# RoPE: a small opening DMA of zeros to the output between the first two loads, with the first row of batch 0 sent early from an fp32 staging row

A Trainium2 kernel in Tile, reviewed for correctness before it was run.

## The reference

~~~python
import numpy as np
def setup_inputs():
    batch, seq_len, num_heads, head_dim = (8, 2048, 16, 64)
    return {'x': np.random.randn(batch, seq_len, num_heads, head_dim).astype(np.float32), 'cos': np.random.randn(seq_len, head_dim // 2).astype(np.float32), 'sin': np.random.randn(seq_len, head_dim // 2).astype(np.float32)}
def reference(x: np.ndarray, cos: np.ndarray, sin: np.ndarray) -> np.ndarray:
    head_dim = x.shape[-1]
    x1 = x[..., :head_dim // 2].copy()
    x2 = x[..., head_dim // 2:].copy()
    cos = cos[None, :, None, :].copy()
    sin = sin[None, :, None, :].copy()
    out1 = x1 * cos - x2 * sin
    out2 = x1 * sin + x2 * cos
    return np.concatenate([out1, out2], axis=-1).astype(np.float32)
import numpy as _np_drawn
_drawn = setup_inputs
def setup_inputs():
    _np_drawn.random.seed(165775339)
    return _drawn()
~~~

## The kernel before

This version passed the check below.

~~~python
from contextlib import ExitStack
import concourse.bass as bass
import concourse.tile as tile
from concourse import bass_utils, mybir
from concourse._compat import with_exitstack
@with_exitstack
def tile_rope_apply_kernel(
    ctx: ExitStack,
    tc: tile.TileContext,
    x: bass.AP,
    cos: bass.AP,
    sin: bass.AP,
    out: bass.AP,
):
    nc = tc.nc
    f16 = mybir.dt.float16
    f32 = mybir.dt.float32
    B, S, H, D = x.shape
    Dh = D // 2
    P = nc.NUM_PARTITIONS
    J = S // P
    NBUF = 5
    const_pool = ctx.enter_context(tc.tile_pool(name="rope_const", bufs=1))
    io_pool = ctx.enter_context(tc.tile_pool(name="rope_io", bufs=NBUF))
    tmp_pool = ctx.enter_context(tc.tile_pool(name="rope_tmp", bufs=1))
    JA = 2
    head = const_pool.tile([P, JA, H, D], f32)
    x0 = x[0].rearrange("(p j) h d -> p j (h d)", j=J)
    sin_f = const_pool.tile([P, J, Dh], f32)
    cos_f = const_pool.tile([P, J, Dh], f32)
    cos_h = const_pool.tile([P, J, Dh], f16)
    sin_h = const_pool.tile([P, J, D], f16)
    nc.sync.dma_start(out=sin_f, in_=sin.rearrange("(p j) d -> p j d", j=J))
    nc.sync.dma_start(
        out=head.rearrange("p j h d -> p (j h d)"),
        in_=x0[:, 0:JA, :].rearrange("p j f -> p (j f)"),
    )
    nc.sync.dma_start(out=cos_f, in_=cos.rearrange("(p j) d -> p j d", j=J))
    loads = []
    def load(b):
        xt = io_pool.tile([P, J, H, D], f16)
        j0 = JA if b == 0 else 0
        dma = nc.gpsimd.dma_start(
            out=xt[:, j0:J, :, :].rearrange("p j h d -> p (j h d)"),
            in_=x[b].rearrange("(p j) h d -> p j (h d)", j=J)[:, j0:J, :].rearrange("p j f -> p (j f)"),
        )
        loads.append(dma)
        return xt
    def store(b, xt, j0=0):
        return nc.gpsimd.dma_start(
            out=out[b].rearrange("(p j) h d -> p j (h d)", j=J)[:, j0:J, :].rearrange("p j f -> p (j f)"),
            in_=xt[:, j0:J, :, :].rearrange("p j h d -> p (j h d)"),
        )
    def rotate(xt, j0, j1):
        v = tmp_pool.tile([P, J, H, D], f16)
        n = j1 - j0
        js = slice(j0, j1)
        shape = [P, n, H, 2, Dh]
        sin_b = sin_h[:, js, :].rearrange("p j (e d) -> p j e d", e=2).unsqueeze(2).to_broadcast(shape)
        cos_b = cos_h[:, js, :].unsqueeze(2).to_broadcast([P, n, 2 * H, Dh])
        xe = xt[:, js, :, :].rearrange("p j h (e d) -> p j h e d", e=2)
        nc.vector.tensor_mul(
            out=v[:, js, :, :].rearrange("p j h (e d) -> p j h e d", e=2),
            in0=xe[:, :, :, ::-1, :],
            in1=sin_b,
        )
        xw = xt[:, js, :, :].rearrange("p j h (e d) -> p j (h e) d", d=Dh)
        nc.vector.tensor_mul(out=xw, in0=xw, in1=cos_b)
        xa = xt[:, js, :, :].rearrange("p j h d -> p (j h d)")
        nc.vector.tensor_add(out=xa, in0=xa, in1=v[:, js, :, :].rearrange("p j h d -> p (j h d)"))
    tiles = [load(0)]
    tiles.append(load(1))
    nc.scalar.copy(
        out=tiles[0][:, 0:JA, :, :].rearrange("p j h d -> p (j h d)"),
        in_=head.rearrange("p j h d -> p (j h d)"),
    )
    nc.scalar.copy(out=sin_h[:, :, Dh:D], in_=sin_f)
    nc.scalar.mul(out=sin_h[:, :, 0:Dh], in_=sin_f, mul=-1.0)
    nc.scalar.copy(out=cos_h, in_=cos_f)
    rotate(tiles[0], 0, JA)
    def part(b, j0, j1):
        return (
            out[b].rearrange("(p j) h d -> p j (h d)", j=J)[:, j0:j1, :].rearrange("p j f -> p (j f)"),
            tiles[b][:, j0:j1, :, :].rearrange("p j h d -> p (j h d)"),
        )
    ring = [loads[0], loads[1]]
    for b in range(2, NBUF):
        tiles.append(load(b))
        ring.append(loads[b])
    for a, b in zip(ring[1:], ring[:-1]):
        tc.add_manual_dep(
            a.ins,
            b.ins.name,
            mybir.DependencyInfo(mybir.DependencyClass.NoSync, mybir.DependencyReason.DATA),
            reason="order of the ring",
        )
    for b in range(B):
        rotate(tiles[b], JA if b == 0 else 0, J)
        if b < B - 1:
            store(b, tiles[b])
        if b + NBUF < B:
            tiles.append(load(b + NBUF))
    dst, src = part(B - 1, 0, 9)
    gate = nc.gpsimd.dma_start(out=dst, in_=src)
    dst, src = part(B - 1, 9, J - JA)
    rest = nc.gpsimd.dma_start(out=dst, in_=src)
    tc.add_manual_dep(
        rest.ins,
        gate.ins.name,
        mybir.DependencyInfo(mybir.DependencyClass.NoSync, mybir.DependencyReason.DATA),
        reason="order of the ring",
    )
    dst, src = part(B - 1, J - JA, J)
    nc.scalar.copy(out=head.rearrange("p j h d -> p (j h d)"), in_=src)
    end = nc.sync.dma_start(out=dst, in_=head.rearrange("p j h d -> p (j h d)"))
    tc.add_manual_dep(
        end.ins,
        gate.ins.name,
        mybir.DependencyInfo(mybir.DependencyClass.Sync, mybir.DependencyReason.DATA),
        reason="the last rows go out behind this part",
    )
_INS = ['x', 'cos', 'sin']
_OUTS = [((8, 2048, 16, 64), 'float32')]
def kernel(**inputs):
    import numpy as _np
    import concourse.bacc as _bacc
    import concourse.tile as _tile
    from concourse import mybir as _mybir
    from concourse.bass_utils import run_bass_kernel_spmd as _run
    nc = _bacc.Bacc("TRN2", target_bir_lowering=False, num_devices=1)
    arrays, args = {}, []
    for name in _INS:
        a = _np.ascontiguousarray(inputs[name])
        if a.dtype.kind in "iu":
            a = a.astype(_np.int64)
        arrays[f"in_{name}_dram"] = a
        args.append(nc.dram_tensor(f"in_{name}_dram", a.shape, _mybir.dt.from_np(a.dtype), kind="ExternalInput").ap())
    for i, (shape, dtype) in enumerate(_OUTS):
        dt = _mybir.dt.from_np(_np.dtype(dtype))
        args.append(nc.dram_tensor(f"out_{i}_dram", shape, dt, kind="ExternalOutput").ap())
    with _tile.TileContext(nc) as tc:
        tile_rope_apply_kernel(tc, *args)
    r = _run(nc, [arrays], core_ids=[0])
    got = tuple(r.results[0][f"out_{i}_dram"] for i in range(len(_OUTS)))
    return got[0]
~~~

## The change

The kernel places a tiny output DMA, one zero per partition, on the GpSimd queue between the loads of batch 0 and batch 1. The real values for row `j = 0` of batch 0 are rotated early from the fp32 head, widened into `head[:, 0]` by ScalarE, and sent on the sync queue behind the opening DMA, so that they replace the zeros. The bulk store of batch 0 then starts at `j = 1`. Everything after that runs as before.

~~~diff
--- before.py
+++ after.py
@@ -68,8 +68,13 @@
         nc.vector.tensor_mul(out=xw, in0=xw, in1=cos_b)
         xa = xt[:, js, :, :].rearrange("p j h d -> p (j h d)")
         nc.vector.tensor_add(out=xa, in0=xa, in1=v[:, js, :, :].rearrange("p j h d -> p (j h d)"))
     tiles = [load(0)]
+    opening = nc.gpsimd.dma_start(
+        out=out[0].rearrange("(p j) h d -> p j (h d)", j=J)[0:P, 0, 0:1],
+        in_=nc.const_aps.tensor(0.0, [P, 1], f32),
+        allow_slow_non_contiguous=True,
+    )
     tiles.append(load(1))
     nc.scalar.copy(
         out=tiles[0][:, 0:JA, :, :].rearrange("p j h d -> p (j h d)"),
         in_=head.rearrange("p j h d -> p (j h d)"),
@@ -82,9 +87,19 @@
         return (
             out[b].rearrange("(p j) h d -> p j (h d)", j=J)[:, j0:j1, :].rearrange("p j f -> p (j f)"),
             tiles[b][:, j0:j1, :, :].rearrange("p j h d -> p (j h d)"),
         )
-    ring = [loads[0], loads[1]]
+    row = head[:, 0, :, :].rearrange("p h d -> p (h d)")
+    dst, src = part(0, 0, 1)
+    nc.scalar.copy(out=row, in_=src)
+    first = nc.sync.dma_start(out=dst, in_=row)
+    tc.add_manual_dep(
+        first.ins,
+        opening.ins.name,
+        mybir.DependencyInfo(mybir.DependencyClass.Sync, mybir.DependencyReason.DATA),
+        reason="the result replaces the zeros",
+    )
+    ring = [loads[0], opening, loads[1]]
     for b in range(2, NBUF):
         tiles.append(load(b))
         ring.append(loads[b])
     for a, b in zip(ring[1:], ring[:-1]):
@@ -96,9 +111,9 @@
         )
     for b in range(B):
         rotate(tiles[b], JA if b == 0 else 0, J)
         if b < B - 1:
-            store(b, tiles[b])
+            store(b, tiles[b], 1 if b == 0 else 0)
         if b + NBUF < B:
             tiles.append(load(b + NBUF))
     dst, src = part(B - 1, 0, 9)
     gate = nc.gpsimd.dma_start(out=dst, in_=src)
~~~

## The check

The check is the build for the chip, then a run in the instruction-level simulator with its race detector on. The run must end, and the outputs must be finite and agree with the reference within bounds. The ways it can end:

A. it passes
B. a data race: two accesses to the same memory (SBUF, PSUM or DRAM) that nothing orders
C. a semaphore race: a wait that different increments can meet, or an increment or clear that is not ordered with a wait and can change what the wait sees
D. deadlock or hang: instructions wait on each other for ever, whether the build finds the cycle, the simulator stops, or the run times out
E. NaN or inf turns up in an output or on the way
F. wrong values: finite, but they differ from the reference by more than the check allows
G. a read of memory that was never written or still holds another tile's data, or an access out of bounds
H. the build refuses the kernel: no space, an operand or instruction that the hardware rules do not allow, or a check of the builder such as low-precision accumulation
I. the chip stops the program with an error

## The review, before the run

**DRAM, row j = 0 of batch 0 (least trusted).** Two DMAs from different queues write the same bytes. `opening` writes element 0 of rows `p*16`, and `first` writes all 1024 elements of those rows. If `first` landed first, 128 output elements would be zero.

The order comes from `tc.add_manual_dep(first.ins, opening.ins.name, ... DependencyClass.Sync ...)`. The dependent instruction comes first in the call, as in the existing `end` on `gate` edge. The class is Sync, so SP should wait on the completion semaphore of `opening`. That full count is what shows the data has landed (the Trainium skill, "DMA: Bandwidth & Descriptors"). A NoSync edge here would have been a race.

**Other writers of the row.** `store(b, tiles[b], 1 if b == 0 else 0)` covers `j = 1..15` for batch 0, so it does not overlap `first` or `opening`. Rows 0 (`first`) and 1..15 (`store`) together cover all 16, so no row is lost.

**Source of the zeros.** `nc.const_aps.tensor(0.0, [P, 1], f32)` is a constant that the builder fills before the kernel body, not a tile. Its ordering against the DMA depends on the start-up code, which is not shown. Nothing in the kernel writes it. Both sides are f32 with shape [128, 1], so no cast is involved.

**Build.** The output side is 128 single elements 16384 elements apart, which makes 128 tiny descriptors. That is slow, and `allow_slow_non_contiguous=True` asks for it explicitly. The keyword itself cannot be confirmed from the text, and this is the main build risk.

**head.** The order of uses is: the sync load, the ScalarE copy into `tiles[0][:, 0:2]`, the ScalarE write of `row`, the read by `first`, and the final ScalarE write of the whole tile before `end`. All of these are accesses to one tracked tile. The write of `row` therefore follows the read of the original rows, and the last copy waits for `first` to finish reading.

**tiles[0].** `nc.scalar.copy(out=row, in_=src)` is traced after `rotate(tiles[0], 0, JA)`, so it reads rotated values. The later `rotate(tiles[0], JA, J)` touches only `j >= 2`. The slot goes to `load(5)` only after the row copy and `store(0)` are done with it.

**Cycles.** The ring is now load 0, `opening`, load 1, load 2, and so on. These are NoSync edges on one queue in program order. `first` needs `opening` and the row copy. The row copy needs the DVE rotation, which needs `head`, `sin_f` and `cos_f`. None of these needs `first`, a later load or a store, so no cycle forms. SP issues `first` before `end`, and `end` waits for `gate`, which does not depend on `end`.

**Slots.** `rope_io` still has 5 slots for batches 0 to 4, and `load(b + 5)` follows the store of batch `b`. `rope_tmp` has one slot, as before. No new tile is allocated: `row` is a view.

**Semaphores.** GpSimd DMAs go from 17 to 18, shared over 8 software DMA lanes. If lanes rotate in issue order, `opening` takes lane 1 and the ninth DMA after it, `load(6)`, could not be on lane 1 before eight more have been issued. The eighth DMA after `opening` is `load(6)`, and it would reuse lane 1. The kernel alone does not make GpSimd observe `opening` before that, because only SP waits on it. Safety here rests on the framework guarding lane reuse. All semaphores are generated, so this is probably handled.

**Shapes and numerics.** `dst`, `src` and `row` are all [128, 1024]. The row is fp16 data widened to fp32, as the casting store did, so the rounding is unchanged. `part` reads `tiles[0]`, which exists when it is called. Every byte of `row` is written before `first` reads it. The fp32 row goes out on the sync queue uncast, which respects the rule that casts belong to GpSimd DMAs.

Chances: A 0.79, B 0.06, C 0.03, D 0.02, E 0.01, F 0.02, G 0.01, H 0.05, I 0.01.

Forecast: A

## The result

The version passed the check. It also gave the right result on a Trainium2 chip.

## An earlier try

An earlier version of this change was refused by the build:

~~~text
ValueError: Not enough space for pool "rope_tmp" with 32 kb per partition, max_allocated=0 in MemoryType.SB. There was 28.84375 kb per partition left
  Pool allocated at kernel.py:25
  line 157, in kernel: tile_rope_apply_kernel(tc, *args)
~~~

From that version to this one:

~~~diff
--- before.py
+++ after.py
@@ -88,7 +88,7 @@
             out[b].rearrange("(p j) h d -> p j (h d)", j=J)[:, j0:j1, :].rearrange("p j f -> p (j f)"),
             tiles[b][:, j0:j1, :, :].rearrange("p j h d -> p (j h d)"),
         )
-    row = const_pool.tile([P, H * D], f32)
+    row = head[:, 0, :, :].rearrange("p h d -> p (h d)")
     dst, src = part(0, 0, 1)
     nc.scalar.copy(out=row, in_=src)
     first = nc.sync.dma_start(out=dst, in_=row)
~~~

## Which parts matter

Each of these was run through the same check:

- the change without its part at lines 86 to 86 (from `ring = [loads[0], loads[1]]`) of the kernel before: produced NaN or inf ("output 0 (8, 2048, 16, 64): relative error nan (under 2e-2 is asked for); farthest at (0, 0, 0, 1): nan for -0.8655598759651184; 130944 of 16777216 elements are not finite")
- the change without its part at lines 100 to 100 (from `store(b, tiles[b])`) of the kernel before: passed the check

## Why

**Row `j = 0` of batch 0 in DRAM.** `opening` writes one zero in each of 128 rows, and `first` writes all 1024 elements of the same rows from another queue. The edge written for this is `tc.add_manual_dep(first.ins, opening.ins.name, ...)` with `DependencyClass.Sync`, so `first` goes out only after `opening` has completed. Left without any order, the zeros could land last and 128 output elements would be wrong.

**Who fills that row.** The run without the part at line 86 decides this. It drops the row copy and `first`, and 130944 elements are not finite, which is 128 × 1023. The farthest element is `(0, 0, 0, 1)`. So `opening` supplies a finite value for element 0 and nothing else, and `first` is the only writer of the other 1023 while the bulk store starts at row 1. It also shows that the constant held a finite value when it was read.

**The narrowed store.** The run that keeps `store(b, tiles[b])` for batch 0 passed. There the store writes row 0 as well, overlapping both `first` and `opening`. The values of `first` and the store agree, since both widen the same fp16 row to fp32. No manual edge joins `first` to that store, and the detector did not object. Either the framework orders overlapping writes to `out` by itself, or such a pair goes unreported. The runs do not tell which, so they do not show that the manual Sync edge is needed; that variant was not run.

**Weight of the leftover zeros.** The bound printed is a relative error under 2e-2. If it is a norm over the whole output, which is not shown, 128 zeroed elements out of 16777216 would give about sqrt(128 / 16777216) ≈ 0.003 and would pass on values. In that case the value check would not catch misplaced zeros, and the correctness of those 128 elements would rest on the order of the two writes.

**SBUF space.** The earlier try decides here. `const_pool.tile([P, H * D], f32)` took 4 KiB per partition, and `rope_tmp` then needed 32 KiB with 28.84375 left. Without that tile 32.84375 KiB remain, a margin of 0.84375 KiB. The sum agrees: 160 KiB of `rope_io` and 15 KiB of constants leave that much of the roughly 208 KiB usable that the Trainium skill gives in "SBUF — State Buffer".

**Sharing `head`.** `row = head[:, 0, :, :]...` is safe because its old content was copied into `tiles[0]` and rotated before `nc.scalar.copy(out=row, in_=src)`, which reads the rotated row. The last copy into `head` overwrites the bytes that `first` reads, so it must wait for `first`. No manual edge says so; the order comes from tracked accesses to one tile. A row copy traced before `rotate(tiles[0], 0, JA)` would send unrotated values (not run).

**The ring.** `ring = [loads[0], opening, loads[1]]` adds only NoSync edges that agree with the order in which the code issues the DMAs. `first` waits on `opening` and the row copy, and neither waits on `first`, so no cycle forms.

## On a chip

The version also gave the right result on a Trainium2 chip, so the simulator pass is borne out, though how many runs were made is not shown. What should order the overwrite there is the completion wait between the two queues: the Trainium skill, "DMA: Bandwidth & Descriptors", says that sharing an engine or queue does not order DMAs and that the full semaphore increment does.

## The review in hindsight

The forecast of A was right. It rested on reading the new edge as dependent first and Sync, together with the row accounting: "Rows 0 (`first`) and 1..15 (`store`) together cover all 16". The run without line 86 bears out the accounting with its 128 × 1023 bad elements.

There are two real flaws. "A NoSync edge here would have been a race" is stated as fact, yet the run with the full store has overlapping writes from two queues with no manual edge and still passes. The outcome of a weaker edge is unknown.

The semaphore paragraph contradicts itself. It calls `load(6)` the ninth DMA after `opening`, then the eighth. Counting load 1 to load 4, store 0, load 5, store 1, load 6 gives eight.

The space check was right: the kernel before fitted, and "No new tile is allocated" means that the pools are unchanged. The margin of under 1 KiB mattered only to the earlier try, which did add a tile.

## What to carry to other kernels

When a bulk store is narrowed and another DMA takes over the gap, count that the pieces together cover every row; here dropping the other DMA left 128 × 1023 elements unwritten. When two DMAs write the same output bytes, look for a wait on the first one's completion, since queue order does not ensure it. Before adding even a 4 KiB tile, sum the pools per partition; reusing a tile whose content is already consumed avoids the cost, provided every later access to it stays ordered.
